# A change to a kernel

A Trainium2 kernel in raw Bass. Each change is traced through the code before it is run; then its result is given, and at the end why.

## The inputs

From the reference program:

~~~python
D_MODEL = 1024
BATCH = 1
SEQ = 512
DEPTH = 2
DEC_BATCH = 8
DEC_SEQ = 8
PAST_LEN = 4096
PAGE_SIZE = 128
N_MEM = 256
D_CONV = D_MODEL
CONV_W = 3
D_SG = D_MODEL
SG_GROUPS = 8
SG_GROUP_DIM = D_SG // SG_GROUPS
CHUNK = 128
X_HEADS = 4
X_HEAD_DIM = D_MODEL // X_HEADS
N_KEYS = 128
N_EXPERTS = N_KEYS * N_KEYS
PEER_HEADS = 8
PEER_TOPK = 16
PEER_QDIM = 256
PEER_HALF = PEER_QDIM // 2
PEER_BLOCK = 128
EPS = 1e-6
N_IN = 3 * D_CONV + 2 * D_SG + 2 * D_MODEL
SPLITS = (D_CONV, 2 * D_CONV, 3 * D_CONV, 3 * D_CONV + D_SG, 3 * D_CONV + 2 * D_SG,
          3 * D_CONV + 2 * D_SG + D_MODEL)
kernel_name = 'hybrid_conv_sgu_peer_decoder_step'
~~~

The reference program's inputs, by name, type and shape:

~~~text
x_prompt: float32 [1, 512, 1024]
x_sample: float32 [8, 8, 1024]
state_conv: float32 [2, 8, 2, 1024]
cache_mem_k: float32 [2, 8, 256, 4, 256]
cache_mem_v: float32 [2, 8, 256, 4, 256]
mem_prompt: float32 [1, 256, 1024]
g_mix: float32 [2, 1024]
w_in: float32 [2, 1024, 7168]
conv_w: float32 [2, 3, 1024]
w_a_out: float32 [2, 1024, 1024]
sg_ln_g: float32 [2, 1024]
sg_ln_b: float32 [2, 1024]
sg_w: float32 [2, 8, 128, 128]
sg_b: float32 [2, 8, 128]
w_b_out: float32 [2, 1024, 1024]
w_mix_o: float32 [2, 1024, 1024]
g_xattn: float32 [2, 1024]
g_mem: float32 [2, 1024]
w_xq: float32 [2, 1024, 1024]
w_xk: float32 [2, 1024, 1024]
w_xv: float32 [2, 1024, 1024]
w_xo: float32 [2, 1024, 1024]
g_ffn: float32 [2, 1024]
w_pq: float32 [2, 1024, 2048]
sub_keys: float32 [2, 8, 2, 128, 128]
peer_u: float32 [2, 16384, 1024]
peer_v: float32 [2, 16384, 1024]
g_final: float32 [1024]
~~~

## The kernel

This version passes the check below. Parts that the changes do not touch are left out, as marked.

~~~python
from contextlib import ExitStack
import concourse.bass as bass
from concourse import mybir
P = 128
DM = 1024
KC = DM // P
SEQ, NSEQ, NDEC = 512, 8, 8
NS = NSEQ * NDEC
GROUPS = [[(0, P), (1, P)], [(2, P), (3, P), (4, NS)]]
GC = 2 * P
NTILE = 5
DEPTH, CW = 2, 3
HEADS, HD, NMEM = 4, 256, 256
MC = NMEM // P
# ... lines 15 to 18 left out
UW = 512
SLOTS = 3
BLK = 4
UF = KC * UW
GRP = 4
NU, NV = 6, 6
WRING = 4
NDIAG = 6
TSLOT = 4
# ... lines 28 to 59 left out
    return sum(tile_picks(rows) for t, rows in GROUPS[p % 2])
# ... lines 61 to 77 left out
def pass_of_pick(m):
# ... lines 79 to 85 stand in the diff
        return last if i else 13.7 * n - last * (n - 1)
    def block(kind, a, owner):
        return [((kind, BLK * a + i), owner, 1, fm) for i in range(BLK)]
# ... lines 89 to 102 stand in the diff
        jobs += [(("zo",), "act", 2, 1)]
# ... lines 104 to 106 left out
    jobs += [(("mo", i), "dve", 2, tm(i, nt)) for i in range(nt)]
# ... lines 108 to 119 stand in the diff
    if g:
        jobs += [(("ss",), "act", 2, 5)]
    for c in range(KC):
        jobs += [(("o", c), "act", 1, 1)]
        if g and c == BESIDE:
            jobs += [(("pt", 2), "dve", 2, 2)]
# ... lines 126 to 132 stand in the diff
    for h in range(PH):
# ... lines 134 to 141 left out
def queries_before(h):
    if h == 0:
# ... lines 144 to 150 stand in the diff
        score = {("sc", h): (0, 0, 3, 8, 13, 18, 24, 29)[h] for h in range(PH)}
        at, out = 0, []
        for j in mine:
# ... lines 154 to 161 left out
    if carries(p):
        first, since = late, end - CLOSE
        for h in range(PH):
            after = [k for k, j in enumerate(mine) if j[0] == ("sc", h)][0] + 1
# ... lines 166 to 176 left out
def plan_jobs():
    jobs, index, bank, before, turn, ahead, starts = [], {}, {}, {}, {}, {}, {}
    spans = plan_sums()[1]
    held_by_sums = [(first + LAG, step)
# ... lines 181 to 187 stand in the diff
            name = (p, *name)
            index[name] = len(jobs)
            jobs.append((name, owner))
# ... lines 191 to 223 left out
def plan_units(index):
    units, last = [], []
    def add(p, kind, n, *job):
        units.append((p, kind, n))
        last.append(index[(p, *job)])
    def add_block(p, kind, a):
        add(p, kind, a, kind, BLK * a + BLK - 1)
    for p in range(2 * DEPTH):
        g = p % 2
        nt = len(GROUPS[g])
# ... lines 234 to 240 left out
                add_block(p, kind, a)
# ... lines 242 to 252 stand in the diff
            for b in range(0, NSEQ, 2):
                add(p, "vb", b // 2, "os", b + 1)
        for n in range(2):
            add(p, "xo", n, "xo", nt - 1)
        for a in range(PH // 2):
            add_block(p, "pq", a)
# ... lines 259 to 264 stand in the diff
def plan_sums():
    on_pe, spans = {}, []
    def span(first, after, step, keep=lambda m: True, bank=6):
# ... lines 268 to 280 left out
        for i, (t, rows) in enumerate(GROUPS[p % 2]):
# ... lines 282 to 287 left out
def decoder_step(nc, A, O):
    jobs, JOB, BANK, BEFORE, TURN, AHEAD, STARTS = plan_jobs()
# ... lines 290 to 296 left out
    dve_order = sorted(dve_turn)
# ... lines 298 to 304 stand in the diff
    with ExitStack() as ctx:
        def sb(name, shape, dt=F32):
            return ctx.enter_context(nc.sbuf_tensor(name, shape, dt))
        def sem(name):
            s = ctx.enter_context(nc.semaphore(name))
            sems.append(s)
            return s
        sems = []
        X = sb("X", [P, NTILE, DM])
# ... lines 314 to 319 left out
        urow = sb("urow", [P, NU, DM])
        vrow = sb("vrow", [P, NV, DM])
        KV = sb("KV", [P, 4 * DM])
        TMP = sb("TMP", [P, 1620])
        ident = sb("ident", [P, P])
        tri = sb("tri", [P, P])
# ... lines 326 to 328 left out
        eps = sb("eps", [P, 1])
# ... lines 330 to 335 left out
        std = sb("std", [P, 8])
        rstd = sb("rstd", [P, 8])
# ... lines 338 to 351 left out
        GV = sb("GV", [72, P])
# ... lines 353 to 366 left out
        SGB, LN_ROW, FFN_ROW = GV[0:KC, :], 32, 64
        mem = RB[:, 0:2 * DM].rearrange("p (m d) -> p m d", m=MC)
# ... lines 369 to 374 stand in the diff
        S = [RB[:, 0:2 * DM], KV[:, 0:2 * DM], RB[:, 2 * DM:3 * DM]]
        XN = RV[:, :].rearrange("p (t d) -> p t d", t=3)
        VT = XN
# ... lines 378 to 381 left out
        sgT = KV[:, 2 * DM:3 * DM].rearrange("p (g t) -> p g t", g=KC)
        sgT64 = KV[0:NS, 3 * DM:3 * DM + 8 * NS].rearrange("p (g t) -> p g t", g=KC)
        kT = KV[:, 0:2 * DM].rearrange("p (c n) -> p c n", c=KC)
        vmem = KV[:, 2 * DM:4 * DM].rearrange("p (m d) -> p m d", m=MC)
# ... lines 386 to 393 left out
        sgw = TMP[:, 0:DM].rearrange("p (g s) -> p g s", g=KC)
# ... lines 395 to 418 left out
        def streams_last(q):
            return peer_tiles[q][0] == 2 * DEPTH - 1
# ... lines 421 to 431 left out
        def pt(job, rows=P):
            return ps[0:rows, BANK[job]:BANK[job] + 2, :].rearrange("p a n -> p (a n)")
        def chunks(ap):
            return ap.rearrange("p (c n) -> p c n", c=KC)
# ... lines 436 to 438 left out
        dve_evac = sem("dve_evac")
        row_spent = sem("row_spent")
# ... lines 441 to 444 left out
        x_in = sem("x_in")
        x_rest = sem("x_rest")
        const_done = sem("const_done")
        par_in = sem("par_in")
        gat_in = sem("gat_in")
# ... lines 450 to 455 left out
        xn_done = sem("xn_done")
        ln_stat = sem("ln_stat")
        ln_std = sem("ln_std")
        vn_done = sem("vn_done")
        zl_done = sem("zl_done")
# ... lines 461 to 466 stand in the diff
        v_out = sem("v_out")
# ... lines 468 to 472 left out
        ffn_in = sem("ffn_in")
# ... lines 474 to 491 left out
        class Chain:
            def __init__(self, eng, s):
                self.eng, self.s, self.n = eng, s, 0
            def mark(self, ins):
                self.n += 1
                ins.then_inc(self.s, 1)
            def wait(self):
                self.eng.wait_ge(self.s, self.n)
            def link(self, ins):
                self.mark(ins)
                self.wait()
        def await_job(eng, name):
            eng.wait_ge(job_done, JOB[name] + 1)
        def await_evac(eng, name):
            eng.wait_ge({"act": act_evac, "dve": dve_evac, "row": row_spent}[owner[name]], TURN[name])
        def tiles_to(p, i):
            return sum(len(GROUPS[q % 2]) for q in range(p)) + i + 1
        def norms_to(p, n, i):
            return 3 * tiles_to(p, -1) + n * len(GROUPS[p % 2]) + i + 1
        def roots_to(p, n, part):
            return sum(len(norm_parts(q, k)) for q in range(p + 1) for k in range(3) if (q, k) < (p, n)) + part + 1
        def layer_of(p):
            return p // 2
# ... lines 515 to 526 left out
        def topk_steps(p, i, step):
            first, after = topk_window(p, i)
# ... lines 529 to 547 left out
        @block.sync
# ... lines 549 to 566 stand in the diff
                    sp.dma_start(state, A["state_conv"][l].rearrange("b j d -> (b j) d")).then_inc(st_in, 16)
                    for b in range(NSEQ):
                        sp.dma_start(sgw8[b * NDEC:(b + 1) * NDEC, :, :],
                                     A["sg_w"][l, :, 0:NDEC, 0:NDEC].rearrange("g t s -> t g s")).then_inc(sg8_in, 16)
                for i, g in enumerate(("sg_ln_g", "sg_ln_b")):
                    sp.dma_start(GV[LN_ROW + i * KC:LN_ROW + (i + 1) * KC, :], A[g][l].rearrange("(c p) -> c p", p=P)).then_inc(ln_in, 16)
                sp.dma_start(SGB, A["sg_b"][l]).then_inc(sgb_in, 16)
                sp.dma_start(GV[FFN_ROW:FFN_ROW + KC, :], A["g_ffn"][l].rearrange("(c p) -> c p", p=P)).then_inc(ffn_in, 16)
# ... lines 575 to 591 left out
            def store_memory(p, kind, src, name, s):
                l = layer_of(p)
                for m in range(MC):
                    await_evac(sp, (p, kind, m))
                    sp.dma_start(O[name][l, 0, m * P:(m + 1) * P].rearrange("p h e -> p (h e)"), src[:, m, :]).then_inc(s, 16)
                sp.wait_ge(s, 32 * (l + 1))
            def load_subkeys(p):
                sp.dma_start(skeys, A["sub_keys"][layer_of(p)].rearrange("h i n k -> n (h i) k")).then_inc(skeys_in, 16)
            asides = []
            for p in range(2 * DEPTH):
                if p:
                    asides.append((LAST_SC[p - 1], load_vectors, (p,)))
                if p % 2:
# ... lines 605 to 623 stand in the diff
                    while asides and JOB[asides[0][0]] < unit_last[i - SLOTS]:
                        job, aside, args = asides.pop(0)
                        await_job(sp, job)
                        aside(*args)
                    q, spent, part = units[i - SLOTS]
                    if spent in TOKEN_KINDS and part == 0:
                        sp.wait_ge(half_read, halves.index((q, spent)) + 1)
                    else:
                        sp.wait_ge(job_done, unit_last[i - SLOTS] + 1)
                if kind in ("kb", "vb"):
                    src = A["cache_mem_k" if kind == "kb" else "cache_mem_v"][layer_of(p), 2 * n:2 * n + 2]
                    src, dst = src.rearrange("b (m p) h e -> p (b m) (h e)", p=P), row_slot((p, kind, n))
                elif kind in TOKEN_KINDS:
                    name, part = cols[kind]
                    src = A[name][layer_of(p), n * 4 * P:(n + 1) * 4 * P, part * DM:(part + 1) * DM].rearrange("(k p) n -> p k n", p=P)
                    dst = row_slot((p, kind, n))
                else:
                    name, part = cols[kind]
                    c0 = part * DM + n * UW
                    src = A[name][layer_of(p), :, c0:c0 + UW].rearrange("(k p) n -> p k n", p=P)
                    dst = slot((p, kind, n))
# ... lines 645 to 649 left out
            for t in range(NTILE):
                sp.wait_ge(y_done, t + 1)
                dst = O["y_prompt"][0, t * P:(t + 1) * P, :] if t < 4 else O["y_sample"].rearrange("b l d -> (b l) d")
                src = final_place(t)
# ... lines 654 to 657 left out
        def _(pool):
# ... lines 659 to 675 left out
            tables = [A[name].rearrange("l n d -> (l n) d") for name in ("peer_u", "peer_v")]
            def gather(table, ring, slot, m):
                q, e = picks[m]
# ... lines 679 to 684 stand in the diff
                        pool.wait_ge(idx_done, turn_of_pick(m))
                    if m >= NU:
                        pool.wait_ge(u_read, m - NU + 1)
                    gather(tables[0], urow, m % NU, m).then_inc(u_in[m % NU], 16)
                if m >= LAG:
# ... lines 690 to 692 left out
                    gather(tables[1], vrow, v % NV, v).then_inc(v_in[v % NV], 16)
        @block.tensor
        def _(pe):
# ... lines 696 to 710 left out
            def peer_to(n):
                while summed[0] < len(on_pe_picks):
                    m = on_pe_picks[summed[0]]
                    if sum_step(m) >= n:
                        return
                    k = on_pe[m]
                    bank = spans[k][2]
                    if m in pe_first:
                        earlier = [j for j in range(k) if spans[j][2] == bank]
                        if earlier:
                            pe.wait_ge(merged, earlier[-1] + 1)
                        for b in (bank, bank + 1):
                            if b in holder:
                                await_evac(pe, holder.pop(b))
                    pe.wait_ge(diag_done, pe_turn[m] + 1)
                    pe.wait_ge(v_in[m % NV], 16 * (m // NV + 1))
                    for b in range(2):
                        o = pe.matmul(ps[:, bank + b, :], diag[:, pe_turn[m] % NDIAG, :],
                                      vrow[:, m % NV, b * 512:(b + 1) * 512],
                                      start=m in pe_first, stop=m in pe_last)
                    o.then_inc(v_on_pe, 1)
                    summed[0] += 1
# ... lines 733 to 735 left out
            def transposes(name, ins, rows_in, cols, step=P):
                begin(name)
                for i, a in enumerate(ins):
                    m = pe.transpose(ps[0:cols, BANK[name] + i * step // 512, i * step % 512:i * step % 512 + rows_in],
                                     a, ident[0:rows_in, 0:rows_in])
                end(m)
# ... lines 742 to 750 left out
            def project_tokens(p, kind, src, tiles):
                for i, rows in enumerate(tiles):
                    begin((p, kind, i))
                first, after = STARTS[p, kind, 0], AHEAD[p, kind, 0]
                whole = KC * (len(tiles) + 1) // 2
                past = 0
# ... lines 757 to 762 stand in the diff
                            past += 1
                            for a in range(2):
                                m = pe.matmul(ps[0:rows, BANK[p, kind, i] + a, :], src[:, k, i * P:i * P + rows],
                                              row_slot((p, kind, n))[:, k % 4, a * 512:(a + 1) * 512],
                                              start=(k == 0), stop=(k == KC - 1))
                        if not n and i + 1 == len(tiles):
                            m.then_inc(half_read, 1)
                        if n and i + 1 < len(tiles):
                            m.then_inc(job_done, 1)
                end(m)
            def spread(name, row, rows, first):
                begin(name)
                for c in range(KC):
                    at = row + first + c
                    m = pe.matmul(pt(name)[:, c * P:(c + 1) * P], ident[row:row + rows, at:at + 1].to_broadcast([rows, P]),
                                  GV[row:row + rows, :], start=True, stop=True)
                end(m)
            def trunk(p):
# ... lines 781 to 783 left out
                nt = len(tiles)
                def norm_transposes(n, first=0, after=nt):
                    for i in range(first, after):
                        rows = tiles[i][1]
# ... lines 788 to 812 stand in the diff
                if g:
                    pe.wait_ge(zl_done, KC * (l + 1))
                    transposes((p, "zo"), [zl[:, c, :] for c in range(KC)], P, 2 + 2 * NSEQ)
                pe.wait_ge(vn_done, tiles_to(p, nt - 1))
                pe.wait_ge(sgb_in, 16 * (p + 1))
                for c in range(KC):
# ... lines 819 to 827 stand in the diff
                        m = pe.matmul(out[:, GC:GC + NS], VT[0:NS, 2, c * P:(c + 1) * P], sgT64[:, c, :], start=False, stop=True)
                    end(m)
                made_by = {"oa": (p, "b", KC - 1), "ob": (p, "mx", KC - 1)}
                for a in range(2):
                    for kind, src in (("ga", hT), ("oa", F1), ("gb", hT), ("ob", F2)):
                        if a == 0 and kind in made_by:
                            await_evac(pe, made_by[kind])
                        for c in range(BLK * a, BLK * a + BLK):
                            project((p, kind, c), c, src)
                await_evac(pe, (p, "ob", KC - 1))
# ... lines 838 to 840 left out
                else:
                    pe.wait_ge(mem_norm, l + 1)
# ... lines 843 to 853 stand in the diff
                def prompt_scores(i):
                    begin((p, "s", i))
                    out = pt((p, "s", i))
                    for h in range(HEADS):
                        await_evac(pe, (p, "q", 2 * h + 1))
# ... lines 859 to 869 left out
                def sample_scores(b):
                    for m in range(MC):
                        await_evac(pe, (p, "kb", b, m))
# ... lines 873 to 877 left out
                                             start=(b == 0 and e == 0 and h % 2 == 0), stop=(b == NSEQ - 1 and e == 1 and h % 2 == 1))
# ... lines 879 to 884 stand in the diff
                if g:
                    key_transposes(1)
                prob_transposes(1, P)
                if g:
                    for b in BEFORE[p, "ss"]:
                        await_evac(pe, b)
# ... lines 891 to 909 left out
                if g:
                    out = pt((p, "os", 0), NS)
                    for b in range(NSEQ):
# ... lines 913 to 915 left out
                        for h in range(HEADS):
                            for m in range(MC):
                                last = pe.matmul(out[:, h * HD:(h + 1) * HD], pS[b][:, 2 * h + m, :],
                                                 cached(p, "vb", b)[:, m, h * HD:(h + 1) * HD],
                                                 start=(b == 0 and m == 0 and h % 2 == 0),
                                                 stop=(b == NSEQ - 1 and m == MC - 1 and h % 2 == 1))
                        end(last)
                    await_evac(pe, (p, "os", NSEQ - 1))
# ... lines 924 to 931 stand in the diff
                for i in range(2):
                    transposes((p, "sk", i), [skeys[:, 8 * i + j, :] for j in range(8)], P, P)
                norm_transposes(2, nt - 1)
                for h in range(PH):
# ... lines 936 to 938 left out
                    await_evac(pe, (p, "pq", 2 * h + 1))
# ... lines 940 to 951 left out
        def _(act):
            ch = Chain(act, act_chain)
            mine, seen, groups, diagonals = owned("act"), [], [0], [0]
# ... lines 955 to 987 left out
            def peer_to(n):
                while asides and asides[0][0] <= n:
                    step, aside, args = asides.pop(0)
                    groups_to(step)
                    aside(*args)
                groups_to(n)
# ... lines 994 to 1012 left out
            def diagonals_to(n):
                while diagonals[0] < len(on_pe_picks) and sum_step(on_pe_picks[diagonals[0]]) - DIAG_EARLY < n:
# ... lines 1015 to 1018 left out
                    act.activation(diag[:, pe_turn[m] % NDIAG, :], ident[:, :], ACT.Copy,
                                   scale=wts[:, m // GRP % WRING, m % GRP:m % GRP + 1]).then_inc(diag_done, 1)
# ... lines 1021 to 1027 left out
            def take(name):
                assert mine[len(seen)] == name, (mine[len(seen)], name)
                seen.append(name)
                finished(name)
            def evac(name, out, in_, func=ACT.Copy):
                take(name)
                act.activation(out, in_, func).then_inc(act_evac, 1)
            def trunk(p):
# ... lines 1036 to 1038 left out
                nt = len(tiles)
                def squares(n):
# ... lines 1041 to 1046 stand in the diff
                                finished((p, "mo", nt - 1))
# ... lines 1048 to 1054 left out
                        act.activation(std[:, first:after], ssq[:, first:after], ACT.Sqrt, bias=eps[:, :], scale=1.0 / DM).then_inc(sq_done, 1)
# ... lines 1056 to 1089 left out
                if not g:
                    emptied((p, "ob", KC - 1))
                    act.wait_ge(mem_in, 16 * (l + 1))
                    for m in range(MC):
                        ch.mark(act.activation(RB[:, (2 + m) * DM:(3 + m) * DM], mem[:, m, :], ACT.Square,
                                               accum_out=ssq[:, 5 + m:6 + m]))
# ... lines 1096 to 1111 stand in the diff
                def exps(i, rows, name):
                    take(name)
                    act.wait_ge(max_done, tiles_to(p, i))
# ... lines 1115 to 1124 left out
                def evac_keys(b):
                    for m in range(MC):
# ... lines 1127 to 1132 stand in the diff
                if g:
# ... lines 1134 to 1168 left out
            for p in range(2 * DEPTH):
# ... lines 1170 to 1179 stand in the diff
            ch = Chain(dve, dve_chain)
            mine, seen, steps = owned("dve"), [], [0]
            def finish(q):
                t, rows = peer_tiles[q][2:]
# ... lines 1184 to 1190 stand in the diff
                first, after, bank, step = spans[k]
                q = picks[after - 1][0]
# ... lines 1193 to 1197 left out
                dve.tensor_tensor(X[:, t, :], X[:, t, :], ps[:, bank:bank + 2, :].rearrange("p a n -> p (a n)"),
                                  ALU.add).then_inc(merged, 1)
# ... lines 1200 to 1232 left out
            def peer_to(n):
                while steps[0] < n:
                    m = steps[0]
                    if m < len(picks):
                        dot(m)
                    if m >= LAG and m - LAG not in on_pe:
                        sum_up(m - LAG)
                    steps[0] += 1
                    for k, (first, after, bank, step) in enumerate(spans):
                        if step == steps[0]:
                            merge(k)
                    aside_to(steps[0])
                    for t in range(NTILE - 1):
                        if steps[0] == final_steps(t)[1]:
                            final_tile(t)
# ... lines 1248 to 1271 left out
            def take(name):
                assert mine[len(seen)] == name, (mine[len(seen)], name)
                seen.append(name)
                peer_to(AHEAD[name])
                await_job(dve, name)
            def done(ins):
                ins.then_inc(dve_evac, 1)
# ... lines 1279 to 1310 left out
            def expert_ids(marks, h, nh, out, l):
# ... lines 1312 to 1314 left out
                ins = dve.scalar_tensor_tensor(out=whole, in0=keys[:, :, 0, :], scalar=float(NK), in1=keys[:, :, 1, :],
# ... lines 1316 to 1424 left out
            def trunk(p):
# ... lines 1426 to 1428 left out
                nt = len(tiles)
# ... lines 1430 to 1432 left out
                def scale(k, part):
                    first, after = norm_parts(p, k)[part]
                    dve.wait_ge(sq_done, roots_to(p, k, part))
                    ch.link(dve.reciprocal(rstd[:, first:after], std[:, first:after]))
                    for i in range(first, after):
# ... lines 1438 to 1444 stand in the diff
                        ins.then_inc(xn_done, 1)
                def evac_norm(k, i):
                    rows = tiles[i][1]
                    take((p, "n", k, i))
                    src = chunks(pt((p, "n", k, i)))[:, :, 0:rows]
                    dst = hT[:, :, i * P:i * P + rows]
                    done(dve.tensor_tensor(dst, src, gain(k).unsqueeze(2).to_broadcast([P, KC, rows]), ALU.mult))
                def add_to_x(kind, i):
                    t, rows = tiles[i]
# ... lines 1454 to 1468 stand in the diff
                                           tri64[:, :].unsqueeze(1).to_broadcast([NS, KC, NS]), ALU.mult))
# ... lines 1470 to 1475 stand in the diff
                        ch.mark(dve.bn_stats(bns[0:rows, i, j, :], VT[0:rows, i, j * 512:(j + 1) * 512]))
                    ch.wait()
# ... lines 1478 to 1492 stand in the diff
                def short_conv(c):
# ... lines 1494 to 1500 left out
                    ins = dve.tensor_tensor(z[:, 2:NZ], hp[:, 0:GC], f[:, 0:GC], ALU.mult)
                    if g:
# ... lines 1503 to 1505 left out
                        ins = dve.tensor_tensor(zs[:, :, 2:10], hp[:, GC:NM].rearrange("p (b n) -> p b n", b=NSEQ),
# ... lines 1507 to 1528 left out
                for a in range(2):
                    for c in range(BLK * a, BLK * a + BLK):
                        short_conv(c)
                    for c in range(BLK * a, BLK * a + BLK):
                        take((p, "b", c))
                        done(dve.tensor_tensor(F1[:, c, 0:n], pf((p, "b", c)), F1[:, c, 0:n], ALU.mult))
                emptied((p, "b", KC - 1))
# ... lines 1536 to 1541 stand in the diff
                for a in range(2):
# ... lines 1543 to 1557 left out
                if not g:
                    dve.wait_ge(mem_std, l + 1)
                    ch.link(dve.reciprocal(rstd[:, 5:7], std[:, 5:7]))
                    for m in range(MC):
                        ins = dve.tensor_scalar(mem[:, m, :], mem[:, m, :], rstd[:, 5 + m:6 + m], None, ALU.mult)
# ... lines 1563 to 1569 stand in the diff
                    if g and i == 1:
                        scale(1, 1)
                    evac_norm(1, i)
                def maxima(i, rows, name):
                    peer_to(AHEAD[name])
                    await_job(dve, name)
                    ch.link(dve.tensor_reduce(rmax[0:rows, i, :], pt(name, rows).rearrange("p (h m) -> p h m", h=HEADS), AX, ALU.max))
                    dve.tensor_scalar(nmax[0:rows, i, :], rmax[0:rows, i, :], -1.0 / 16.0, None, ALU.mult).then_inc(max_done, 1)
# ... lines 1578 to 1595 left out
                if g:
# ... lines 1597 to 1599 left out
                    await_job(dve, (p, "pt", 1))
# ... lines 1601 to 1604 left out
                    for b in range(NSEQ):
                        ins = dve.tensor_tensor(pS[b], chunks(pt((p, "pt", 2)))[:, :, 0:NS], only(b), ALU.mult)
# ... lines 1607 to 1621 stand in the diff
            ch.mark(dve.memset(eps[:, :], EPS))
            ch.mark(dve.memset(ssq[:, :], 1.0))
# ... lines 1624 to 1628 left out
            dve.sem_inc(const_done, 1)
# ... lines 1630 to 1644 left out
def kernel(**inputs):
# ... lines 1646 to 1651 left out
    for name in _INS:
        a = _np.ascontiguousarray(inputs[name])
        arrays[f"in_{name}_dram"] = a
        ins[name] = nc.dram_tensor(f"in_{name}_dram", a.shape, _mybir.dt.from_np(a.dtype), kind="ExternalInput").ap()
# ... lines 1656 to 1660 left out
~~~

## The check

Each version is built for the chip and then run in the instruction-level simulator with its race detector on. The run must end, and the outputs must be finite and agree with the reference within bounds. A version can fail by a data race, a semaphore race, a deadlock, NaN or inf, wrong values, a read of memory that it has not written, or a refusal by the build. The simulator fills memory that was never written with NaN and refuses most reads of bytes that still belong to an earlier tile.

## Change 1, to the kernel above

~~~diff
--- before.py
+++ after.py
@@ -79,7 +79,8 @@
     return max(p for p in range(2 * DEPTH) if pick_base(p) <= m)
 def groups_by_step(at):
     return min(at, STEPS_IN_ALL - LAG) // GRP
-def phase_jobs(g):
+def phase_jobs(p):
+    g = p % 2
     nt = len(GROUPS[g])
     fm, last = 8 * ncols(g) * 4 / 2290, 7.1
     def tm(i, n):
@@ -89,14 +90,17 @@
     jobs = [(("par",), "act", 1, 0.2)]
     if g:
         jobs += [(("st",), "act", 1, 1)]
-    jobs += [(("sw",), "dve", 2, 1)]
+    if p:
+        jobs += [(("sw",), "dve", 2, 1)]
     if g:
         jobs += [(("sw64",), "dve", 1, 1)]
     jobs += [(("n", 0, i), "dve", 2, 2 if i else 14) for i in range(nt)]
     jobs += [(("v", i), "act", 2, tm(i, nt)) for i in range(nt)]
+    if not p:
+        jobs += [(("sw",), "dve", 2, 1)]
     for a in range(2):
         jobs += block("c", a, "act")
-        if a == 0:
+        if a == 0 and p:
             jobs += [(("lg",), "dve", 2, 1), (("lb",), "dve", 2, 2 * nt)]
         jobs += block("h", a, "dve") + block("b", a, "dve") + block("u", a, "act")
     if g:
@@ -108,12 +112,16 @@
     if not g:
         jobs += [(("mt", m), "dve", 2, 1) for m in range(MC)]
         jobs += [(("k", m), "act", 2, tm(m, MC)) for m in range(MC)]
-        jobs += [(("vv", m), "act", 2, tm(m, MC)) for m in range(MC)]
+    values = [(("vv", m), "act", 2, tm(m, MC)) for m in range(MC)]
+    if not g and p:
+        jobs += values
     jobs += [(("kt", m), "act", 2, 1) for m in range(MC)]
     jobs += [(("n", 1, i), "dve", 2, 2 if i or g else 14) for i in range(nt)]
     jobs += [(("q", c), "act", 1, fm) for c in range(KC)]
     keys = [[(("kb", b, m), "act", 2, 2.6) for m in range(MC)] if g else [] for b in range(NSEQ)]
     jobs += [(("s", 0), "act", 2, 4), (("s", 1), "act", 2, 4)]
+    if not p:
+        jobs += values
     jobs += keys[0] + [(("pt", 0), "act", 2, 2)] + keys[1] + [(("pt", 1), "act", 2, 2)]
     for b in range(2, NSEQ):
         jobs += keys[b]
@@ -126,7 +134,8 @@
     if g:
         jobs += [(("os", b), "act" if b == NSEQ - 1 else "none", 2, 3.5) for b in range(NSEQ)]
         jobs += [(("ot",), "act", 1, 3)]
-    jobs += [(("fg",), "row", 2, 2)]
+    if p:
+        jobs += [(("fg",), "row", 2, 2)]
     jobs += [(("xo", i), "dve", 2, tm(i, nt)) for i in range(nt)]
     norms = [(("n", 2, i), "act", 2, 2) for i in range(nt)]
     jobs += norms[:-1] + [(("sk", 0), "act", 2, 2), (("sk", 1), "act", 2, 2)] + norms[-1:]
@@ -144,7 +153,7 @@
         return (0, 1)
     return tuple(range(2 if h == 1 else 2 * h + 2, min(2 * h + 4, 2 * PH)))
 def places(p):
-    mine = phase_jobs(p % 2)
+    mine = phase_jobs(p)
     late = [k for k, j in enumerate(mine) if j[0] == ("pq", 0)][0]
     early = [k for k, j in enumerate(mine) if j[0] == ("c", 0)][0]
     if p == 0:
@@ -181,7 +190,7 @@
                     for first, after, at, step in spans]
     user, counts, cursor = {}, {"act": 0, "dve": 0, "row": 0, "none": 0}, 0
     for p in range(2 * DEPTH):
-        mine = phase_jobs(p % 2)
+        mine = phase_jobs(p)
         place = places(p)
         names = [j[0] for j in mine]
         for k, (name, owner, width, cost) in enumerate(mine):
@@ -242,11 +251,14 @@
         for n in range(2):
             add(p, "mo", n, "mo", nt - 1)
         if not g:
-            for kind in ("k", "vv"):
+            for kind in ("k", "vv") if p else ("k",):
                 for n in range(2):
                     add(p, kind, n, kind, MC - 1)
         for a in range(2):
             add_block(p, "q", a)
+        if not p:
+            for n in range(2):
+                add(p, "vv", n, "vv", MC - 1)
         if g:
             for b in range(0, NSEQ, 2):
                 add(p, "kb", b // 2, "kb", b + 1, MC - 1)
@@ -259,6 +271,8 @@
     return units, last
 def norm_parts(p, n):
     nt = len(GROUPS[p % 2])
+    if p == 0 and n == 0:
+        return [(i, i + 1) for i in range(nt)]
     return [(0, nt)] if n == 0 or n == 1 and p % 2 == 0 else [(0, nt - 1), (nt - 1, nt)]
 def plan_peer():
     return [(p, i, t, rows) for p in range(2 * DEPTH) for i, (t, rows) in enumerate(GROUPS[p % 2])]
@@ -298,7 +312,7 @@
     pe_first = {min(m for m in on_pe if on_pe[m] == i): i for i in range(len(spans))}
     pe_last = {max(m for m in on_pe if on_pe[m] == i): i for i in range(len(spans))}
     tile_last = {m: q for m, (q, k) in enumerate(picks) if k == tile_picks(peer_tiles[q][3]) - 1}
-    width = {name: j[2] for p in range(2 * DEPTH) for name, j in (((p, *j[0]), j) for j in phase_jobs(p % 2))}
+    width = {name: j[2] for p in range(2 * DEPTH) for name, j in (((p, *j[0]), j) for j in phase_jobs(p))}
     units, unit_last = plan_units(JOB)
     UNIT = {u: i for i, u in enumerate(units)}
     owner = dict(jobs)
@@ -369,6 +383,9 @@
         memT = RB[:, 2 * DM:4 * DM].rearrange("p (c n) -> p c n", c=KC)
         ktok = RB[:, 0:2 * DM].rearrange("p (m d) -> p m d", m=MC)
         qT, oT = F1, F2
+        first_memT = urow[:, 0:2, :].rearrange("p s d -> p (s d)").rearrange("p (c n) -> p c n", c=KC)
+        first_ktok = urow[:, 2:4, :]
+        first_lg, first_lb, first_fg, first_bias = [vrow[:, i, :] for i in range(4)]
         spent = m16[:, :, :].rearrange("p (h i) n -> p h i n", i=2)
         sel = spent[:, :, 1, :]
         part_of = m16[:, :, :].bitcast(U16).rearrange("p (h i) n -> p h i n", i=2)[:, :, 0, :].rearrange("p h (j n) -> p h j n", j=2)
@@ -461,6 +478,7 @@
         zlo_out = sem("zlo_out")
         vn_out = sem("vn_out")
         mem_in = sem("mem_in")
+        spread_in = sem("spread_in")
         mem_std = sem("mem_std")
         mem_norm = sem("mem_norm")
         k_out = sem("k_out")
@@ -549,18 +567,27 @@
         def _(sp):
             def load_x(t):
                 x = A["x_prompt"][0, t * P:(t + 2) * P, :].rearrange("(t p) d -> p t d", p=P)
-                sp.dma_start(X[:, t:t + 2, :], x).then_inc(x_rest if t else x_in, 16)
+                sp.dma_start(X[:, t:t + 2, :], x).then_inc(x_rest, 16)
+            def load_first():
+                for t in range(2):
+                    sp.dma_start(X[:, t, :], A["x_prompt"][0, t * P:(t + 1) * P, :]).then_inc(x_in, 16)
+            def load_spread():
+                for dst, src in ((first_lg, A["sg_ln_g"][0]), (first_lb, A["sg_ln_b"][0]),
+                                 (first_bias, A["sg_b"][0].rearrange("g t -> (g t)")), (first_fg, A["g_ffn"][0])):
+                    sp.dma_start(dst, src.partition_broadcast(P)).then_inc(spread_in, 16)
             def load_sample():
                 sp.dma_start(X[0:NS, 4, :], A["x_sample"].rearrange("b l d -> (b l) d")).then_inc(x_rest, 16)
             def load_vectors(p):
                 load_early(p)
+                load_gating(p)
                 load_late(p)
             def load_early(p):
                 l = layer_of(p)
                 for i, g in enumerate(("g_mix", "g_xattn", "g_mem")):
                     sp.dma_start(PAR[i * KC:(i + 1) * KC, :], A[g][l].rearrange("(c p) -> c p", p=P)).then_inc(par_in, 16)
                 sp.dma_start(PAR[3 * KC:6 * KC, :], A["conv_w"][l].rearrange("j (c p) -> (j c) p", p=P)).then_inc(par_in, 16)
-                sp.dma_start(sgw, A["sg_w"][l].rearrange("g t s -> t g s")).then_inc(gat_in, 16)
+            def load_gating(p):
+                sp.dma_start(sgw, A["sg_w"][layer_of(p)].rearrange("g t s -> t g s")).then_inc(gat_in, 16)
             def load_late(p):
                 l = layer_of(p)
                 if p % 2:
@@ -605,19 +632,24 @@
                     asides.append(((p, "zo"), store_values, (p,)))
                 asides.append(((p, "ob", KC - 1), load_memory, (p,)))
                 if not p % 2:
-                    asides.append(((p, "k", MC - 1), store_memory, (p, "k", ktok, "new_mem_k_p", k_out)))
+                    asides.append(((p, "k", MC - 1), store_memory, (p, "k", ktok if p else first_ktok, "new_mem_k_p", k_out)))
+                if not p % 2 and p:
                     asides.append(((p, "vv", MC - 1), store_memory, (p, "vv", vmem, "new_mem_v_p", v_out)))
                 asides.append(((p, "ss") if p % 2 else (p, "s", 1), load_subkeys, (p,)))
+                if not p:
+                    asides.append(((p, "vv", MC - 1), store_memory, (p, "vv", vmem, "new_mem_v_p", v_out)))
             cols = {"c": ("w_in", 1), "h": ("w_in", 2), "b": ("w_in", 0), "u": ("w_in", 3), "v": ("w_in", 4),
                     "ga": ("w_in", 5), "gb": ("w_in", 6), "oa": ("w_a_out", 0), "ob": ("w_b_out", 0),
                     "mo": ("w_mix_o", 0), "k": ("w_xk", 0), "vv": ("w_xv", 0), "q": ("w_xq", 0),
                     "xo": ("w_xo", 0), "pq": ("w_pq", 0)}
             halves = [(q, spent) for q, spent, part in units if spent in TOKEN_KINDS and part == 0]
-            load_x(0)
+            load_first()
             load_early(0)
             for i, (p, kind, n) in enumerate(units):
                 if i == 2:
+                    load_gating(0)
                     load_late(0)
+                    load_spread()
                     load_x(2)
                     load_sample()
                 if i >= SLOTS:
@@ -679,6 +711,7 @@
                 return pool.indirect_dma_start(
                     ring[:, slot, :], None, table,
                     bass.IndirectOffsetOnAxis(ap=idx[:, q % TSLOT, e:e + 1], axis=0))
+            pool.wait_ge(k_out, 32)
             for m in range(STEPS_IN_ALL):
                 if m < len(picks):
                     if m == 0 or turn_of_pick(m) > turn_of_pick(m - 1):
@@ -757,6 +790,8 @@
                 for n in range(2):
                     await_unit((p, kind, n))
                     for i, rows in enumerate(tiles):
+                        if kind == "v" and not n:
+                            await_evac(pe, (p, "n", 0, i))
                         for k in range(4 * n, 4 * n + 4):
                             if past < whole:
                                 peer_to(first + (after - first) * past // whole)
@@ -788,25 +823,30 @@
                         pe.wait_ge(xn_done, norms_to(p, n, i))
                         src = norm_rows(p, n, i)
                         transposes((p, "n", n, i), [src[0:rows, c * P:(c + 1) * P] for c in range(KC)], rows, P)
-                    if after == nt:
+                    if n and after == nt:
                         await_evac(pe, (p, "n", n, nt - 1))
                 pe.wait_ge(par_in, 64 * (p + 1))
                 transposes((p, "par"), [PAR[:, :]], 6 * KC, P)
                 if g:
                     pe.wait_ge(st_in, 16 * (l + 1))
                     transposes((p, "st"), [state[:, c * P:(c + 1) * P] for c in range(KC)], 2 * NSEQ, P, 2 * NSEQ)
-                pe.wait_ge(gat_in, 16 * (p + 1))
-                transposes((p, "sw"), [sgw[:, c, :] for c in range(KC)], P, P)
+                def gating_transposes():
+                    pe.wait_ge(gat_in, 16 * (p + 1))
+                    transposes((p, "sw"), [sgw[:, c, :] for c in range(KC)], P, P)
+                if p:
+                    gating_transposes()
                 if g:
                     pe.wait_ge(sg8_rep, l + 1)
                     transposes((p, "sw64"), [sgw64[:, c, :] for c in range(KC)], NS, NS, NS)
                 norm_transposes(0)
                 project_tokens(p, "v", hT, [rows for t, rows in tiles])
+                if not p:
+                    gating_transposes()
                 for a in range(2):
                     for kind in "chbu":
                         for c in range(BLK * a, BLK * a + BLK):
                             project((p, kind, c), c, hT)
-                        if kind == "c" and a == 0:
+                        if kind == "c" and a == 0 and p:
                             pe.wait_ge(ln_in, 32 * (p + 1))
                             spread((p, "lg"), LN_ROW, 2 * KC, 0)
                             spread((p, "lb"), LN_ROW, 2 * KC, KC)
@@ -819,9 +859,10 @@
                     begin((p, "mx", c))
                     out = pf((p, "mx", c))
                     pick_row = ident[0:KC, c:c + 1].to_broadcast([KC, P])
-                    pe.matmul(out[:, 0:GC], pick_row, SGB.unsqueeze(1).to_broadcast([KC, 2, P]), start=True, stop=False)
+                    if p:
+                        pe.matmul(out[:, 0:GC], pick_row, SGB.unsqueeze(1).to_broadcast([KC, 2, P]), start=True, stop=False)
                     for i in range(2):
-                        m = pe.matmul(out[:, i * P:(i + 1) * P], VT[:, i, c * P:(c + 1) * P], sgT[:, c, :], start=False, stop=(i == 1))
+                        m = pe.matmul(out[:, i * P:(i + 1) * P], VT[:, i, c * P:(c + 1) * P], sgT[:, c, :], start=not p, stop=(i == 1 or not p))
                     if g:
                         pe.matmul(out[:, GC:GC + NS], pick_row, SGB[:, 0:NDEC].unsqueeze(1).to_broadcast([KC, NSEQ, NDEC]),
                                   start=True, stop=False)
@@ -843,11 +884,11 @@
                     for m in range(MC):
                         transposes((p, "mt", m), [mem[:, m, c * P:(c + 1) * P] for c in range(KC)], P, P)
                     await_evac(pe, (p, "mt", MC - 1))
-                    for kind in ("k", "vv"):
-                        project_tokens(p, kind, memT, [P] * MC)
+                    for kind in ("k", "vv") if p else ("k",):
+                        project_tokens(p, kind, memT if p else first_memT, [P] * MC)
                     await_evac(pe, (p, "k", MC - 1))
                 for m in range(MC):
-                    transposes((p, "kt", m), [ktok[:, m, c * P:(c + 1) * P] for c in range(KC)], P, P)
+                    transposes((p, "kt", m), [(ktok if p else first_ktok)[:, m, c * P:(c + 1) * P] for c in range(KC)], P, P)
                 norm_transposes(1)
                 for c in range(KC):
                     project((p, "q", c), c, hT)
@@ -879,6 +920,8 @@
                     return last
                 prompt_scores(0)
                 prompt_scores(1)
+                if not p:
+                    project_tokens(p, "vv", first_memT, [P] * MC)
                 if g:
                     key_transposes(0)
                 prob_transposes(0, P)
@@ -924,8 +967,9 @@
                     transposes((p, "ot"), [probs[0][0:NS, c * P:(c + 1) * P] for c in range(KC)], NS, P, NS)
                     await_evac(pe, (p, "ot"))
                 await_evac(pe, (p, "o", KC - 1))
-                pe.wait_ge(ffn_in, 16 * (p + 1))
-                spread((p, "fg"), FFN_ROW, KC, 0)
+                if p:
+                    pe.wait_ge(ffn_in, 16 * (p + 1))
+                    spread((p, "fg"), FFN_ROW, KC, 0)
                 project_tokens(p, "xo", oT, [rows for t, rows in tiles])
                 norm_transposes(2, 0, nt - 1)
                 pe.wait_ge(skeys_in, 16 * (p + 1))
@@ -1041,6 +1085,8 @@
                     for first, after in norm_parts(p, n):
                         for i in range(first, after):
                             t, rows = tiles[i]
+                            if n == 0 and p == 0:
+                                act.wait_ge(x_in, 16 * (i + 1))
                             if n == 0 and l:
                                 act.wait_ge(x_final, tiles_to(p - 2, i))
                             if n == 1 and not g:
@@ -1096,16 +1142,19 @@
                     ch.wait()
                     act.activation(std[:, 5:7], ssq[:, 5:7], ACT.Sqrt, bias=eps[:, :], scale=1.0 / DM).then_inc(mem_std, 1)
                 squares(1)
+                def evac_values():
+                    for m in range(MC):
+                        evac((p, "vv", m), vmem[:, m, :], pt((p, "vv", m)))
                 if not g:
                     for m in range(MC):
-                        evac((p, "k", m), ktok[:, m, :], pt((p, "k", m)))
-                    for m in range(MC):
-                        evac((p, "vv", m), vmem[:, m, :], pt((p, "vv", m)))
+                        evac((p, "k", m), (ktok if p else first_ktok)[:, m, :], pt((p, "k", m)))
+                    if p:
+                        evac_values()
                 if p:
                     act.wait_ge(idx_done, turns_to(p - 1, 1))
                 for m in range(MC):
                     evac((p, "kt", m), kT[:, :, m * P:(m + 1) * P], chunks(pt((p, "kt", m))))
-                if not g:
+                if not g and p:
                     act.wait_ge(k_out, 32 * (l + 1))
                 for c in range(KC):
                     evac((p, "q", c), qT[:, c, 0:n], pf((p, "q", c)))
@@ -1127,6 +1176,8 @@
                         evac((p, "kb", b, m), kbT[b % 2][:, :, m * P:(m + 1) * P], chunks(pt((p, "kb", b, m))))
                 exps(0, P, (p, "s", 0))
                 exps(1, P, (p, "s", 1))
+                if not p:
+                    evac_values()
                 if g:
                     evac_keys(0)
                 evac_probs(0)
@@ -1170,10 +1221,10 @@
                 if not p:
                     act.wait_ge(const_done, 2)
                     act.activation(std[:, 7:8], eps[:, :], ACT.Sqrt)
-                    act.wait_ge(x_in, 16)
                 trunk(p)
             assert len(seen) == len(mine)
             peer_to(STEPS_IN_ALL)
+            act.activation(std[:, 7:8], eps[:, :], ACT.Sqrt)
             final_square(NTILE - 1)
         @block.vector
         def _(dve):
@@ -1184,7 +1235,8 @@
                 if rows < P:
                     half = normed(q)[0:rows, :]
                     ch.link(dve.tensor_copy(half, X[rows:P, t, :]))
-                    ch.mark(dve.memset(X[rows:P, t, :], 0.0))
+                    if not streams_last(q):
+                        ch.mark(dve.memset(X[rows:P, t, :], 0.0))
                     ch.link(dve.tensor_tensor(X[0:rows, t, :], X[0:rows, t, :], half, ALU.add))
                 dve.sem_inc(x_final, 1)
             def merge(k):
@@ -1438,7 +1490,7 @@
                         t, rows = tiles[i]
                         if k == 2:
                             ins = dve.scalar_tensor_tensor(out=norm_rows(p, k, i)[0:rows, :], in0=X[0:rows, t, :],
-                                                           scalar=rstd[0:rows, i:i + 1], in1=pt((p, "fg"), rows),
+                                                           scalar=rstd[0:rows, i:i + 1], in1=pt((p, "fg"), rows) if p else first_fg,
                                                            op0=ALU.mult, op1=ALU.mult)
                         else:
                             ins = dve.tensor_scalar(norm_rows(p, k, i)[0:rows, :], X[0:rows, t, :], rstd[0:rows, i:i + 1], None, ALU.mult)
@@ -1454,15 +1506,19 @@
                     take((p, kind, i))
                     done(dve.tensor_tensor(X[0:rows, t, :], X[0:rows, t, :], pt((p, kind, i), rows), ALU.add))
                 peer_to(AHEAD[p, "par"])
-                scale(0, 0)
+                for part in range(len(norm_parts(p, 0))):
+                    scale(0, part)
                 if g:
                     dve.wait_ge(sg8_in, 16 * NSEQ * (l + 1))
                     s64 = sgw64.rearrange("p g (b s) -> p g b s", b=NSEQ)
                     for c in range(KC):
                         rep = dve.tensor_copy(s64[:, c], sgw8[:, c, :].unsqueeze(1).to_broadcast([NS, NSEQ, NDEC]))
                     rep.then_inc(sg8_rep, 1)
-                take((p, "sw"))
-                done(dve.tensor_tensor(sgT, chunks(pt((p, "sw"))), tri[:, :].unsqueeze(1).to_broadcast([P, KC, P]), ALU.mult))
+                def evac_gating():
+                    take((p, "sw"))
+                    done(dve.tensor_tensor(sgT, chunks(pt((p, "sw"))), tri[:, :].unsqueeze(1).to_broadcast([P, KC, P]), ALU.mult))
+                if p:
+                    evac_gating()
                 if g:
                     take((p, "sw64"))
                     done(dve.tensor_tensor(sgT64, chunks(ps[0:NS, BANK[p, "sw64"], :]),
@@ -1470,6 +1526,8 @@
                 emptied((p, "par"))
                 for i in range(nt):
                     evac_norm(0, i)
+                if not p:
+                    evac_gating()
                 for i, (t, rows) in enumerate(tiles):
                     emptied((p, "v", i))
                     for j in range(2):
@@ -1478,15 +1536,19 @@
                     dve.bn_aggr(bna[0:rows, i, :], bns[0:rows, i, :, :]).then_inc(ln_stat, 1)
                 dve.wait_ge(ln_std, p + 1)
                 ch.link(dve.reciprocal(rstd[:, 0:nt], std[:, 0:nt]))
-                take((p, "lg"))
-                take((p, "lb"))
+                if p:
+                    take((p, "lg"))
+                    take((p, "lb"))
+                else:
+                    dve.wait_ge(spread_in, 64)
                 for i, (t, rows) in enumerate(tiles):
                     v = VT[0:rows, i, :]
                     ch.link(dve.tensor_scalar(v, v, bna[0:rows, i, 0:1], rstd[0:rows, i:i + 1], ALU.subtract, ALU.mult))
-                    ch.link(dve.tensor_tensor(v, v, pt((p, "lg"), rows), ALU.mult))
-                    dve.tensor_tensor(v, v, pt((p, "lb"), rows), ALU.add).then_inc(vn_done, 1)
-                dve.wait_ge(vn_done, tiles_to(p, nt - 1))
-                dve.sem_inc(dve_evac, 2)
+                    ch.link(dve.tensor_tensor(v, v, pt((p, "lg"), rows) if p else first_lg, ALU.mult))
+                    dve.tensor_tensor(v, v, pt((p, "lb"), rows) if p else first_lb, ALU.add).then_inc(vn_done, 1)
+                if p:
+                    dve.wait_ge(vn_done, tiles_to(p, nt - 1))
+                    dve.sem_inc(dve_evac, 2)
                 if not g:
                     ch.mark(dve.memset(z[:, 0:CW - 1], 0.0))
                 ts = tmp[:, GC:NM].rearrange("p (b n) -> p b n", b=NSEQ)
@@ -1536,6 +1598,9 @@
                 for c in range(KC):
                     take((p, "mx", c))
                     out = pf((p, "mx", c))
+                    if not p:
+                        pair_of = out[:, 0:GC].rearrange("p (i t) -> p i t", i=2)
+                        ch.link(dve.tensor_tensor(pair_of, pair_of, first_bias[:, c * P:(c + 1) * P].unsqueeze(1).to_broadcast([P, 2, P]), ALU.add))
                     emptied((p, "u", c))
                     done(dve.tensor_tensor(F2[:, c, 0:n], F2[:, c, 0:n], out[:, 0:n], ALU.mult))
                     emptied((p, "mx", c))
@@ -1563,7 +1628,7 @@
                     ins.then_inc(mem_norm, 1)
                     for m in range(MC):
                         take((p, "mt", m))
-                        done(dve.tensor_tensor(memT[:, :, m * P:(m + 1) * P], chunks(pt((p, "mt", m))),
+                        done(dve.tensor_tensor((memT if p else first_memT)[:, :, m * P:(m + 1) * P], chunks(pt((p, "mt", m))),
                                                gain(2).unsqueeze(2).to_broadcast([P, KC, P]), ALU.mult))
                     scale(1, 0)
                 for i in range(nt):
@@ -1607,15 +1672,17 @@
                         ins.then_inc(ps_done, 1)
                     dve.wait_ge(ps_done, NSEQ * (l + 1))
                     dve.sem_inc(dve_evac, 1)
-                peer_to(AHEAD[p, "fg"])
-                await_job(dve, (p, "fg"))
+                if p:
+                    peer_to(AHEAD[p, "fg"])
+                    await_job(dve, (p, "fg"))
                 for i in range(nt):
                     if i == nt - 1:
                         scale(2, 0)
                     add_to_x("xo", i)
                 scale(2, 1)
-                dve.wait_ge(xn_done, norms_to(p, 2, nt - 1))
-                dve.sem_inc(row_spent, 1)
+                if p:
+                    dve.wait_ge(xn_done, norms_to(p, 2, nt - 1))
+                    dve.sem_inc(row_spent, 1)
                 for k in range(len(head_groups(p))):
                     top_group(p, k)
                 weigh_group(p, len(head_groups(p)) - 1)
~~~

### Trace

1. Hunks in order.
- `phase_jobs(p)`: in pass 0, `sw` moves after `v`, `lg`/`lb`/`fg` vanish, and `vv` moves after `s` 1.
- `places`, `plan_jobs` and `width` take `p`.
- `plan_units`: pass 0 streams `vv` after `q`.
- `norm_parts(0, 0)`: one part per tile.
- New views: `first_memT` (urow 0-1), `first_ktok` (urow 2-3), `first_lg`, `first_lb`, `first_fg` and `first_bias` (vrow 0-3). New semaphore `spread_in`.
- SP: `load_first` sends two DMAs on `x_in`; `load_spread` sends four on `spread_in`; gating load split off; asides reordered.
- Pool: `pool.wait_ge(k_out, 32)`.
- PE: per-tile wait in `v`; `sw` transposes later; `lg`, `lb`, `fg` spreads and bias matmul skipped in pass 0; `vv` moved.
- ACT: `x_in` wait per tile; `vv` evacuation moved; `k_out` wait skipped in pass 0; extra Sqrt at the end.
- DVE: conditional memset; broadcast operands in pass 0; in-place PSUM bias add; skipped waits and increments.

2. Job lists against engine order. Pass 0 has `v`, then `sw`, then `c`. PE runs `project_tokens(p, "v", ...)` and then `gating_transposes()`; DVE runs `evac_norm` for both tiles and then `evac_gating()`. `vv` comes after `s` 1 on PE (after `prompt_scores(1)`) and on ACT (after `exps(1, ...)`). `lg`, `lb` and `fg` leave the job list together with their spreads, `take` calls and manual increments (`sem_inc(dve_evac, 2)`, `sem_inc(row_spent, 1)`), so the turn counts stay consistent. The unit order `k`, `q`, `vv` matches PE as well.

3. Does the added wait in `v` block PE? `await_evac(pe, (p, "n", 0, i))` needs the DVE evacuation of norm i, whose transposes PE issued in `norm_transposes(0)`. The tail wait there is now skipped only for n = 0. For every pass the wait for i = nt - 1 stands ahead of that tile's matmuls, and the second half n = 1 follows in PE order. It closes without a cycle.

4. Bytes of `first_memT` and `first_ktok`. The `mt` evacuation writes urow 0-1; PE's `await_evac(pe, (p, "mt", MC - 1))` stands before `project_tokens(p, "k", ...)`. ACT writes urow 2-3 and `await_evac(pe, (p, "k", MC - 1))` stands before the `kt` transposes. The first gather overwrites urow slot 0 after `pool.wait_ge(idx_done, ...)`. Pass 0's first indices come from `top_group`, which needs `pq` products, and PE issues those after `vv`; matmuls complete in program order by the Trainium skill's TensorE page. The outgoing DMA of `first_ktok` is covered by `pool.wait_ge(k_out, 32)`, which takes both stores at 16 each. SP's store waits only on the `k` evacuations, so no cycle with Pool appears.

5. Bytes of vrow 0-3. Four DMAs add 16 each; DVE's `dve.wait_ge(spread_in, 64)` needs all of them, before `first_lg`, and hence before `first_bias` and `first_fg`. The last read, `first_fg` in `scale(2, 1)`, increments `xn_done`, which PE awaits before the norm transposes and the `pq` work that leads to indices. V gathers come later. This closes.

6. The `mx` banks in pass 0. Two matmuls each have `start=True`, on columns 0:128 and 128:256 of one bank. The second clears bits, not data, and nothing accumulates afterwards, so both products survive. DVE then adds `first_bias[:, c * P:(c + 1) * P]`, shape [P, 128] broadcast to [P, 2, 128]; there is one PSUM tensor and one SBUF tensor, fp32 output. `ch.link` separates this from the multiplication. The index is (g t) with g = c, as the old `pick_row` chose. Legal and equal in value.

7. The split of `x_in`. Earlier one DMA loaded both tiles and ACT waited for 16. Now `for t in range(2): sp.dma_start(X[:, t, :], ...).then_inc(x_in, 16)` issues two DMAs with nothing between them. ACT in `squares(0)` of pass 0 does `act.wait_ge(x_in, 16 * (i + 1))`.
 - i = 0: wait for 16, with up to 32 increments in flight.
 - i = 1: wait for 32, which needs everything.
 Is 16 proof that tile 0 has landed? Each DMA covers 128 partitions, so k = 16 engines each post +1 at their own time. Engine 0 may post for tile 0 and tile 1 while engine 15 has posted neither: for instance 8 engines at two posts make 16 with 8 shares of tile 0 missing. The Trainium skill's DMA page names exactly this: two DMAs in flight sharing one semaphore let the earlier wait pass before its data lands, and completion is not FIFO per issuing engine. So the wait for 16 can be met by increments of either DMA, and the Square of `X[:, 0, :]` behind it is not ordered with its load. No other line closes it before that read: `const_done` says nothing of `X[:, 0, :]`, and the former `act.wait_ge(x_in, 16)` ahead of `trunk(p)` has been removed. Three other multi-DMA semaphores here (`par_in` at 64, `spread_in` at 64, `k_out` at 32) are waited for at their full totals.

8. Removed waits on GV loads. `load_late(0)` still writes the LN_ROW and FFN_ROW rows with `ln_in` and `ffn_in`, yet pass 0 no longer waits for 32 or 16. `load_vectors(1)` writes the same rows again. Is anything ordering the two writes? `sgb_in` is still awaited, and its DMA follows the LN ones; each has 8 partitions, so the strongly ordered increments on the same engines would in practice carry them, and `spread_in` does likewise for FFN. No semaphore of the LN or FFN DMA itself is waited for, however. If they did not carry them, this would be a second weakness, of the write-write kind, met at the pass 1 load. The pass 1 waits at 64 and 32 demand all increments, so those counts are sound.

9. Remaining places. The final Sqrt writes `std[:, 7:8]`, as the first warm-up did, on the same engine, outside the columns used for tiles. Skipping the memset for the last stream leaves rows NS:P of X tile 4 finite; the rest of `final_tile` and `final_square` is left out. `vmem` (KV 2*DM on) holds `sgT` in pass 0, but ACT fills it after `mx` is long finished. The place where `v_out` is awaited before KV is reused is partly left out.

10. Weighing. Jobs, counts, aliases and PSUM forms appear sound. The `x_in` wait is the earliest fault, standing in the program on every schedule at the first ACT square: a threshold of 16 that increments from two unordered DMAs can meet. The GV overwrite comes later and is less certain. The forecast is a semaphore race at `x_in`; the chance of passing rests on a detector that would treat completions from one SP queue as ordered.

Verdict before the run: it fails with a semaphore race (chance of passing: 21 in 100).

### Result

The version failed with a semaphore race.

~~~text
SemaphoreRace: Activation (I-17845) waits for semaphore $111 x_in >= 16, which can be met by SP (I-52) (incremented it to 16) and also by SP (I-53) (incremented it to 32): on hardware the wait may pass after either.
~~~

## Trying a fix

Step 7 found it: Activation I-17845 is the tile 0 wait for x_in >= 16, while SP I-52 and I-53 are the two loads. Each tile needs its own semaphore. Step 8's unawaited `ln_in` and `ffn_in` loads are ordered too, before pass 1 rewrites GV.

~~~diff
--- before.py
+++ after.py
@@ -461,4 +461,5 @@
         pool_chain = sem("pool_chain")
         x_in = sem("x_in")
+        x_in_1 = sem("x_in_1")
         x_rest = sem("x_rest")
         const_done = sem("const_done")
@@ -571,5 +572,5 @@
             def load_first():
                 for t in range(2):
-                    sp.dma_start(X[:, t, :], A["x_prompt"][0, t * P:(t + 1) * P, :]).then_inc(x_in, 16)
+                    sp.dma_start(X[:, t, :], A["x_prompt"][0, t * P:(t + 1) * P, :]).then_inc((x_in, x_in_1)[t], 16)
             def load_spread():
                 for dst, src in ((first_lg, A["sg_ln_g"][0]), (first_lb, A["sg_ln_b"][0]),
@@ -856,4 +857,7 @@
                 pe.wait_ge(vn_done, tiles_to(p, nt - 1))
                 pe.wait_ge(sgb_in, 16 * (p + 1))
+                if not p:
+                    pe.wait_ge(ln_in, 32)
+                    pe.wait_ge(ffn_in, 16)
                 for c in range(KC):
                     begin((p, "mx", c))
@@ -1087,5 +1091,5 @@
                             t, rows = tiles[i]
                             if n == 0 and p == 0:
-                                act.wait_ge(x_in, 16 * (i + 1))
+                                act.wait_ge((x_in, x_in_1)[i], 16)
                             if n == 0 and l:
                                 act.wait_ge(x_final, tiles_to(p - 2, i))
~~~

Each of the two X loads of `load_first` now has its own semaphore, waited for at its full 16, so neither can satisfy the other's wait. The PE waits reach totals that `load_late(0)` supplies without needing PE, and they precede the job that releases the pass 1 load, so no cycle appears. One semaphore is added. The main risk is a second fault in the moved `vv` work or the aliased rows, partly hidden by left-out lines. Chance of passing: 80 in 100.

The patched version passed the check.

The run confirms one semaphore per tile load: the patch cures the reported race and keeps the per-tile split. "Each tile needs its own semaphore" is too strict: with `x_in` alone, a wait on SP for 16 between the two loads would also keep the second load's increments out of the first count. The separate PE waits on `ln_in` and `ffn_in` hold pass 0's `mx` matmuls until unused GV rows land. "They precede the job that releases the pass 1 load" rests on the left-out `LAST_SC`. The patched version was not run on a chip.

## Why change 1 failed

The Trainium skill's DMA page decides the case: where two DMAs in flight share a semaphore, a wait for the first one's count can pass before its data has landed. Before the change one `load_x(0)` DMA brought both tiles as the only increment of `x_in`, and ACT waited for its full 16.

A run on a chip could read stale data: the DMA page reports stale partitions on trn2 from this pattern. This kernel was not run there.

The trace in hindsight. The forecast before the first run was right, and step 7 decided it: 8 engines with two posts each do make 16.

Step 8's doubt about GV is not settled by the two runs shown. The failing run reported only the `x_in` race, and the patched version adds waits on `ln_in` and `ffn_in`, so its pass does not show what happens without them. Step 8's remark that `spread_in` "does likewise for FFN" has the issue order in its favour: the four broadcasts are issued after `load_late(0)`.

Step 4 leans on the left-out `turn_of_pick` and the left-out body of `top_group`, step 6 on the left-out `pf`, and step 9 on left-out parts of `final_tile`. The passing run supports their conclusions in the simulator.

To carry over. When a change splits one DMA into several on the same semaphore and lets a reader wait for part of the total, check whether another in-flight DMA's increments can fill that partial count. A wait for all of them or a semaphore for each DMA shows which data has landed. A partial count on a shared semaphore is also sound where the increments that it does not count are ordered after the wait, or after the increments that it does count.
